# A change to a kernel

A Trainium2 kernel in raw Bass. Each change is traced through the code before it is run; then its result is given, and at the end why.

## The inputs

From the reference program:

~~~python
D_MODEL = 1024
BATCH = 1
SEQ = 512
DEPTH = 1
RMS_EPS = 1e-6
HG_HEADS = 4
HG_DK = 128
HG_DV = 128
HG_WIDTH = 512
HG_CHUNK = 64
RW_HEADS = 8
RW_HEAD = 64
RW_WIDTH = 512
RW_DECAY_LORA = 64
RW_AAA_LORA = 64
RW_GATE_LORA = 128
RW_GN_EPS = 64e-5
RW_COLS = 1792
IN_WIDTHS = (512, 512, 512, 512, 1792, 1024, 1024)
IN_COLS = 5888
PK_HEADS = 8
PK_DIM = 128
PK_HALF = 64
N_KEYS = 128
N_EXPERTS = 16384
PK_TOPK = 16
PEER_BLOCK = 128
PLE_DIM = 256
kernel_name = "hgrn2_rwkv7_peer_hybrid_block"
_drawn_inputs = setup_inputs
def setup_inputs(seed: int = 0) -> dict:
    key = jax.random.key(seed)
    ks = jax.random.split(key, 32)
    f32 = jnp.float32
    def nrm(k, shape, scale):
        return jax.random.normal(k, shape, f32) * scale
    def gain(k, shape):
        return 1.0 + 0.02 * jax.random.normal(k, shape, f32)
    return {
        "x": nrm(ks[0], (BATCH, SEQ, D_MODEL), 1.0),
        "p": nrm(ks[1], (DEPTH, BATCH, SEQ, PLE_DIM), 1.0),
        "norm_mix_w": gain(ks[2], (DEPTH, D_MODEL)),
        "w_in": nrm(ks[3], (DEPTH, D_MODEL, IN_COLS), D_MODEL ** -0.5),
        "hg_lb": nrm(ks[4], (DEPTH + 1, HG_WIDTH), 0.1),
        "hg_norm_w": gain(ks[5], (DEPTH, HG_WIDTH)),
        "rw_mu": jax.random.uniform(ks[6], (DEPTH, RW_COLS), f32),
        "rw_w0": jax.random.uniform(ks[7], (DEPTH, RW_WIDTH), f32, minval=-5.5, maxval=-0.5),
        "rw_w2": nrm(ks[8], (DEPTH, RW_DECAY_LORA, RW_WIDTH), 0.1),
        "rw_a0": nrm(ks[9], (DEPTH, RW_WIDTH), 0.1),
        "rw_a2": nrm(ks[10], (DEPTH, RW_AAA_LORA, RW_WIDTH), 0.1),
        "rw_g2": nrm(ks[11], (DEPTH, RW_GATE_LORA, RW_WIDTH), RW_GATE_LORA ** -0.5),
        "rw_k_k": 0.85 + nrm(ks[12], (DEPTH, RW_WIDTH), 0.02),
        "rw_k_a": gain(ks[13], (DEPTH, RW_WIDTH)),
        "rw_r_k": nrm(ks[14], (DEPTH, RW_WIDTH), 0.1),
        "rw_ln_w": gain(ks[15], (DEPTH, RW_WIDTH)),
        "rw_ln_b": nrm(ks[16], (DEPTH, RW_WIDTH), 0.02),
        "w_branch_hg": nrm(ks[17], (DEPTH, HG_WIDTH, D_MODEL), HG_WIDTH ** -0.5),
        "w_branch_rw": nrm(ks[18], (DEPTH, RW_WIDTH, D_MODEL), RW_WIDTH ** -0.5),
        "w_out": nrm(ks[19], (DEPTH, D_MODEL, D_MODEL), D_MODEL ** -0.5),
        "norm_ffn_w": gain(ks[20], (DEPTH, D_MODEL)),
        "peer_wq": nrm(ks[21], (DEPTH, D_MODEL, PK_HEADS * PK_DIM), D_MODEL ** -0.5),
        "peer_keys": nrm(ks[22], (DEPTH, 2, N_KEYS, PK_HALF), PK_HALF ** -0.5),
        "peer_u": nrm(ks[23], (DEPTH, N_EXPERTS, D_MODEL), D_MODEL ** -0.5),
        "peer_v": nrm(ks[24], (DEPTH, N_EXPERTS, D_MODEL), PK_HEADS ** -0.5),
        "norm_ple_w": gain(ks[25], (DEPTH, D_MODEL)),
        "ple_proj": nrm(ks[26], (DEPTH, PLE_DIM, D_MODEL), PLE_DIM ** -0.5),
        "ple_gate": nrm(ks[27], (DEPTH, D_MODEL, D_MODEL), D_MODEL ** -0.5),
        "final_norm_w": gain(ks[28], (D_MODEL,)),
    }
def setup_inputs(seed=0):
    import zlib
    import numpy as np
    out = dict(_drawn_inputs(seed))
    spreads = {}
    factors = {'hg_lb': 5.641,
     'hg_norm_w': 43.839,
     'rw_w2': 2.951,
     'rw_a0': 2.946,
     'rw_k_k': 126.347,
     'rw_k_a': 4.35,
     'rw_ln_w': 50.81,
     'rw_ln_b': 54.07,
     'norm_ple_w': 200.0,
     'final_norm_w': 20.478,
     'norm_ffn_w': 16.422}
    for name, (base, spread) in spreads.items():
        noise = np.random.default_rng([zlib.crc32(name.encode()), seed]).standard_normal(out[name].shape)
        drawn = base * np.exp(spread * noise) if base else spread * noise
        out[name] = __import__('jax').numpy.asarray(drawn.astype(out[name].dtype))
    for name, factor in factors.items():
        out[name] = (out[name] * factor).astype(out[name].dtype)
    return out
~~~

## The kernel

This version passes the check below. Parts that the changes do not touch are left out, as marked.

~~~python
from contextlib import ExitStack
import concourse.bass as bass
from concourse import mybir
F32 = mybir.dt.float32
I32 = mybir.dt.int32
U32 = mybir.dt.uint32
ALU = mybir.AluOpType
ACT = mybir.ActivationFunctionType
AX = mybir.AxisListType
P = 128
SEQ = 512
D = 1024
KD = D // P
NB = SEQ // P
EPS = 1e-6
GN_EPS = 64e-5
HG_HEADS = 4
RW_HEADS = 8
PAIRS = RW_HEADS // 2
RH = 64
LEVELS = [64, 32, 16, 8, 4, 2, 1]
STRIP = 256
RING = 3
PK_HEADS = 8
N_KEYS = 128
TOPK = 16
PLE = 256
CAND = [TOPK // (i + 1) for i in range(TOPK)]
N_CAND = sum(CAND)
EXP_HALF = 0.6065306597126334
# ... lines 31 to 36 stand in the diff
for _name, _n in [("norm_mix", 8), ("mu", 14), ("w0", 4), ("a0", 4), ("k_k", 4), ("k_a", 4), ("r_k", 4),
                  ("ln_w", 4), ("ln_b", 4), ("lb0", 4), ("lb1", 4), ("hg_norm", 4), ("norm_ple", 8)]:
    COLS[_name] = (_at, _n)
    _at += _n
N_COLS = _at
RW_STRIPS = [14, 10, 11, 8, 9, 12, 13]
FEATURE_STRIPS = RW_STRIPS + [0, 1, 2, 3, 6, 7]
TOKEN_STRIPS = [4, 5]
GATE_STRIPS = list(range(15, 23))
class Link:
    def __init__(self, eng, sem):
        self.eng, self.sem, self.n = eng, sem, 0
    def __call__(self, ins):
        ins.then_inc(self.sem, 1)
        self.n += 1
        self.eng.wait_ge(self.sem, self.n)
    def restart(self):
        self.eng.sem_clear(self.sem)
        self.n = 0
class Core:
    def __init__(self, nc, ctx):
        self.nc, self.phase_sems = nc, []
        self.const = ctx.enter_context(nc.sbuf_tensor("const", [P, 3072], F32))
        self.arena = ctx.enter_context(nc.sbuf_tensor("arena", [P, 97 * SLOT], F32))
        self.bank = [ctx.enter_context(nc.psum_tensor(f"bank{i}", [P, 512], F32)) for i in range(8)]
        at = 0
        def const(n):
            nonlocal at
            at += n
            return self.const[:, at - n:at]
        self.ident = const(P)
        self.ones_pair = const(P)
        self.ones_full = const(P)
        self.mask_t = const(len(LEVELS) * P).rearrange("p (l t) -> p l t", t=P)
        self.mask_n = const(len(LEVELS) * P).rearrange("p (l t) -> p l t", t=P)
        self.causal = const(2 * P).rearrange("p (a t) -> p a t", a=2)
        self.masks = self.const[:, 0:at]
        self.cols = const(N_COLS)
        self.lb = const(4)
        self.one_minus_lb = const(4)
        self.one_minus_ka = const(4)
        self.iota_cand = const(N_CAND)
        self.stats = const(64)
        self.zero_col = const(1)
    def sem(self, name):
        self.phase_sems.append(self.nc.alloc_semaphore(name=name))
        return self.phase_sems[-1]
    def end_phase(self):
# ... lines 85 to 99 left out
def make_constants(core, gp, made):
# ... lines 101 to 107 left out
    did(gp.affine_select(out=core.ident, in_=core.ident, pattern=[[-1, P]], compare_op=ALU.not_equal, fill=1.0,
# ... lines 109 to 119 left out
        for mask, half, lo in ((core.mask_t, 1, 0), (core.mask_n, 0, n_)):
# ... lines 121 to 126 left out
    did(gp.iota(core.iota_cand, pattern=[[1, N_CAND]], base=0, channel_multiplier=0,
                allow_small_or_imprecise_dtypes=True))
    assert n == N_CONSTANTS
def project(core, x, w_in_strips, params, w2, a2, g2):
    nc = core.nc
    m = mixer_inputs(core)
    bank = core.bank
# ... lines 134 to 186 left out
    with nc.Block() as block:
# ... lines 188 to 202 left out
        def _(pe):
# ... lines 204 to 206 left out
            for dk in range(KD):
                for b in range(NB):
                    if dk >= 2 and b == 0:
                        pe.wait_ge(h_ready, dk - 1)
                    ins = pe.transpose(bank[6 + dk % 2][:, b * P:(b + 1) * P], xs[:, b, dk * P:(dk + 1) * P], core.ident)
                ins.then_inc(turned, 1)
            pe.wait_ge(h_ready, KD)
            def strips(i, count):
                for s in range(count):
                    pe.wait_ge(strip_loaded[s], 16 * (i + 1))
                    for half in range(2):
                        tile = 2 * s + half
                        if not (isinstance(i, int) and i == 0):
# ... lines 220 to 256 left out
        def _(act):
# ... lines 258 to 264 left out
            for b in (0, 2):
                act.activation(xs[:, b, :], x_in[:, b, :], ACT.Copy, scale=rstd[:, b:b + 1]).then_inc(scaled_a, 1)
            act.wait_ge(loaded_p, 48)
            for dk in range(KD):
                act.wait_ge(turned, dk + 1)
                act.activation(m["h_t"][:, dk, :], bank[6 + dk % 2][:], ACT.Copy,
# ... lines 271 to 274 left out
            def take_rw(t):
# ... lines 276 to 278 left out
                act.activation(raw[t % 2][:, 1:SEQ + 1], bank[t % 6][:], ACT.Copy).then_inc(cols_taken, 1)
# ... lines 280 to 305 left out
            for j in range(12):
# ... lines 307 to 313 left out
                if not 4 <= j < 8:
                    dest = m["hq"][:, j, :] if j < 4 else m["hgo"][:, j - 8, :]
                    ins = act.activation(dest, bank[t % 6][:], ACT.Copy)
# ... lines 317 to 319 left out
            for t in range(n_feature, n_feature + 2 * NB):
                act.wait_ge(cols_ready, t + 1)
                s, b = divmod(t - n_feature, NB)
                act.activation(m["vh"][:, b, s * STRIP:(s + 1) * STRIP], bank[t % 6][:, 0:STRIP],
                               ACT.Copy).then_inc(cols_taken, 1)
        @block.vector
        def _(v):
# ... lines 327 to 337 left out
            v.tensor_scalar(mean, ssq, 1.0 / D, EPS, ALU.mult, ALU.add).then_inc(ms_ready, 1)
# ... lines 339 to 352 left out
            link(v.tensor_tensor(top, lb_t[:, 2, :], lb_t[:, 3, :], ALU.add))
            link(v.reciprocal(lb_t[:, 0, :], top))
            link(v.tensor_tensor(core.lb, lb_t[:, 2, :], lb_t[:, 0, :], ALU.mult))
            v.tensor_scalar(core.one_minus_lb, core.lb, -1.0, 1.0, ALU.mult, ALU.add)
            at, n = COLS["k_a"]
            link(v.tensor_scalar(core.one_minus_ka, core.cols[:, at:at + n], -1.0, 1.0, ALU.mult, ALU.add))
            def mix_shift(t):
# ... lines 360 to 362 left out
                v.scalar_tensor_tensor(out=dest, in0=diff[:, 0, :], scalar=core.col("mu", c),
                                       in1=raw[t % 2][:, 1:SEQ + 1], op0=ALU.mult, op1=ALU.add).then_inc(mixed, 1)
# ... lines 365 to 372 left out
            for j in range(PAIRS):
# ... lines 374 to 376 left out
                v.tensor_tensor_scan(m["cum"][:, j, :], chunk_ones, m["ld"][:, j, :], 0.0, ALU.mult, ALU.add)
            def finish_kk(j):
                a, k, kk = m["nb"][:, j, :], m["k"][:, j, :], m["kk"][:, j, :]
                v.wait_ge(lora_taken, 2 * j + 2)
                link(v.tensor_scalar(ka[:, 0, :], a, core.col("k_a", j), core.one_minus_ka[:, j:j + 1], ALU.mult, ALU.add))
# ... lines 382 to 391 left out
            for j in range(12):
# ... lines 393 to 399 left out
                elif j < 8:
                    h = j - 4
                    v.tensor_scalar(m["hcum"][:, h, :], sig[:, j % 2, :], core.one_minus_lb[:, h:h + 1],
                                    core.lb[:, h:h + 1], ALU.mult, ALU.add).then_inc(hg_used, 1)
                    v.wait_ge(hg_used, j + 1)
                    v.tensor_scalar(m["hk"][:, h, :], m["hcum"][:, h, :], -1.0, 1.0, ALU.mult,
                                    ALU.add).then_inc(f_ready, 1)
# ... lines 407 to 411 left out
            for h in range(HG_HEADS):
                ins = v.tensor_tensor_scan(m["hcum"][:, h, :], chunk_ones, ln_f[:, h, :], 0.0, ALU.mult, ALU.add)
            link(ins)
def mix(core):
    nc = core.nc
    m = mixer_inputs(core)
    bank = core.bank
# ... lines 419 to 461 left out
    with nc.Block() as block:
# ... lines 463 to 468 left out
        def _(act):
            act.wait_ge(first_state, 1)
            act.nop().then_inc(act_end, 1)
            with act.Fori(0, NB) as c:
# ... lines 473 to 476 left out
                act.activation(v_stage, m["v"][:, :, now], ACT.Copy).then_inc(s["staged"], 1)
                act.activation(v_h, m["vh"][:, bass.ds(c, 1), :], ACT.Copy)
                act.activation(k_stage, m["hk"][:, :, now], ACT.Copy).then_inc(s["staged"], 1)
# ... lines 480 to 488 left out
                act.activation(v_tok, heads_of(bank[6]), ACT.Copy).then_inc(s["tok_taken"], 1)
# ... lines 490 to 494 left out
                act.activation(k_tok, heads_of(bank[7]), ACT.Copy).then_inc(s["tok_taken"], 1)
                act.wait_ge(s["tok_ready"], after("tok_ready", c, 3))
                act.activation(b_tok, heads_of(bank[6]), ACT.Copy).then_inc(s["tok_taken"], 1)
                level_exp(2)
                act.wait_ge(s["tok_ready"], after("tok_ready", c, 4))
                act.activation(k_tok_h, heads_of(bank[7]), ACT.Copy).then_inc(s["tok_taken"], 1)
                for b in range(2):
                    act.wait_ge(s["x_first"], after("x_first", c, b + 1))
                    act.activation(x_n[:, 4 * b:4 * b + 4, :], heads_of(bank[head_bank["z"][b]]),
                                   ACT.Copy).then_inc(s["x_first_taken"], 1)
                for i in range(n_inv):
                    for b in range(2):
                        act.wait_ge(inv_y[b], c * n_inv + i + 1)
                        act.activation(y_sb[:, b], heads_of(bank[head_bank["y"][b]]),
                                       ACT.Copy).then_inc(inv_y_taken[b], 1)
# ... lines 510 to 512 left out
                for e in range(2):
                    ins = act.activation(rhs[:, 4 * e:4 * e + 4, :],
                                         bank[(2, 5)[e]][:, 0:PAIRS * RH].rearrange("p (j v) -> p j v", v=RH), ACT.Copy)
                ins.then_inc(s["rhs_taken"], 1)
                act.wait_ge(s["u_ready"], after("u_ready", c, 1))
                act.activation(u, bank[3][:].rearrange("p (h v) -> p h v", v=RH), ACT.Copy).then_inc(s["u_taken"], 1)
                act.wait_ge(s["hg_out"], after("hg_out", c, 1))
                act.activation(m["hq"][:, :, now], heads_of(bank[0]), ACT.Copy)
                act.wait_ge(s["out_ready"], after("out_ready", c, 1))
                act.activation(m["ld"][:, :, now], heads_of(bank[4]), ACT.Copy).then_inc(act_end, 1)
        @block.vector
        def _(v):
            link = Link(v, vector_link)
            v.wait_ge(first_state, 1)
            v.nop().then_inc(dve_end, 1)
            with v.Fori(0, NB) as c:
# ... lines 529 to 570 left out
                for j in range(PAIRS):
# ... lines 572 to 578 left out
                    if j == 0:
                        v.wait_ge(s["hg_scores"], after("hg_scores", c, 1))
                        v.tensor_tensor(att_t, heads_of(bank[0]), core.ident.unsqueeze(1).to_broadcast([P, HG_HEADS, P]),
                                        ALU.mult).then_inc(s["hg_att"], 1)
                    if j % 2 == 1:
# ... lines 584 to 587 left out
                        v.tensor_tensor(x_t[:, heads, :], x_t[:, heads, :],
                                        core.ident.unsqueeze(1).to_broadcast([P, 4, P]), ALU.add).then_inc(s["xt_first"], 1)
# ... lines 590 to 607 left out
                for h in range(HG_HEADS):
                    v.scalar_tensor_tensor(out=state_h[:, h, :], in0=state_h[:, h, :], scalar=e_inter[:, h, P - 1:P],
                                           in1=heads_of(bank[1])[:, h, :], op0=ALU.mult, op1=ALU.add)
                v.wait_ge(s["state_ready"], after("state_ready", c, 1))
                link(v.tensor_tensor(state, state_0, bank[6][:, 0:PAIRS * RH].rearrange("p (j v) -> p j v", v=RH), ALU.add))
# ... lines 613 to 615 left out
        def _(pe):
            pe.wait_ge(first_state, 1)
            pe.nop().then_inc(pe_end, 1)
            with pe.Fori(0, NB) as c:
# ... lines 620 to 623 left out
                def turn(src, to):
                    for j in range(4):
                        ins = pe.transpose(bank[to][:, j * P:(j + 1) * P], src[:, j, :], core.ident)
# ... lines 627 to 658 left out
                for b in range(2):
# ... lines 660 to 662 left out
                    for j in range(4):
                        ins = pe.transpose(bank[head_bank["z"][b]][:, j * P:(j + 1) * P], x_t[:, 4 * b + j, :], core.ident)
# ... lines 665 to 734 left out
                pe.nop().then_inc(pe_end, 1)
def finish(core, x, w_in_strips, g2, w_branch_hg, w_branch_rw, w_out, norm_ffn, wq):
    nc = core.nc
    m = mixer_inputs(core)
    bank = core.bank
# ... lines 740 to 748 left out
    x2 = core.slots(41, 8, D)[:, X2_AT[0], :]
# ... lines 750 to 787 left out
    with nc.Block() as block:
        @block.sync
        def _(sp):
# ... lines 791 to 804 left out
            sp.dma_start(x2, x[0:P, :]).then_inc(x_loaded, 16)
# ... lines 806 to 808 left out
        def _(pe):
# ... lines 810 to 853 left out
            for half in range(2):
                for k in range(4):
                    dk = 4 * half + k
                    ins = pe.transpose(bank[6 + half][:, k * P:(k + 1) * P], h_tok[:, dk * P:(dk + 1) * P], core.ident)
# ... lines 858 to 871 left out
        def _(act):
            act.wait_ge(g2_loaded, 16)
            act.nop().then_inc(gates_taken, 4)
            with act.Fori(0, PAIRS) as j:
                one = bass.ds(j, 1)
                act.wait_ge(y_done, j + 1)
                act.activation(g2_now, g2_all[:, bass.ds(j * P, P)], ACT.Copy).then_inc(g2_staged, 1)
# ... lines 879 to 893 left out
            act.activation(junk, x2, ACT.Square, accum_out=ssq).then_inc(squares, 1)
            act.wait_ge(ms_ready, 1)
            act.activation(root, mean, ACT.Sqrt).then_inc(x2_rooted, 1)
            for half in range(2):
                act.wait_ge(turned, half + 1)
                act.activation(h_t[:, 4 * half:4 * half + 4, :], bank[6 + half][:].rearrange("p (k t) -> p k t", t=P),
                               ACT.Copy).then_inc(turned_taken, 1)
            for h in range(PK_HEADS):
                act.wait_ge(q_ready, h + 1)
                act.activation(q_t[:, h, :], bank[h % 2][:, 0:P], ACT.Copy).then_inc(turned_taken, 1)
        @block.vector
        def _(v):
            link = Link(v, v_link)
            v.nop().then_inc(y_done, 1)
            with v.Fori(0, PAIRS) as j:
# ... lines 909 to 916 left out
                v.scalar_tensor_tensor(out=yc, in0=bank[4][:], scalar=-1.0 / RH, in1=y, op0=ALU.mult,
                                       op1=ALU.add).then_inc(centred, 1)
                v.wait_ge(o_sum, j + 1)
                v.tensor_scalar(o_root, bank[7][:], 1.0 / P, EPS, ALU.mult, ALU.add).then_inc(rooting, 1)
# ... lines 921 to 923 left out
                v.tensor_scalar(y_root, bank[4][:], 1.0 / RH, GN_EPS, ALU.mult, ALU.add).then_inc(rooting, 1)
# ... lines 925 to 927 left out
                link(v.tensor_scalar(out, yc, col("ln_w"), col("ln_b"), ALU.mult, ALU.add))
                link(v.tensor_tensor(out, out, rk, ALU.add))
# ... lines 930 to 937 left out
            for t in range(KD):
# ... lines 939 to 943 left out
                v.tensor_tensor(merged[:, t, :], gates_0[:, t, :], gates_0[:, KD + t, :], ALU.add).then_inc(merged_ready, 1)
            v.wait_ge(x_loaded, 16)
            for half in range(2):
                v.wait_ge(out_ready, half + 1)
                part = x2[:, half * 512:(half + 1) * 512]
                v.tensor_tensor(part, part, bank[4 + half][:], ALU.add).then_inc(x2_ready, 1)
            v.wait_ge(squares, 1)
            v.tensor_scalar(mean, ssq, 1.0 / D, EPS, ALU.mult, ALU.add).then_inc(ms_ready, 1)
# ... lines 952 to 954 left out
            v.scalar_tensor_tensor(out=h_tok, in0=x2, scalar=rstd, in1=norm_row, op0=ALU.mult,
                                   op1=ALU.mult).then_inc(h_ready, 1)
def experts(core, x, w_out, wq, keys_t, u_emb, v_emb, ple_gate, ple_proj, p_in, final_norm, out):
    nc = core.nc
    bank = core.bank
    m = mixer_inputs(core)
    turns = NB * PK_HEADS // 2
    per_block = PK_HEADS // 2
    picks = 2 * TOPK
    depth = 8
    diags = 4
    uses = picks // depth
    x2, h_tok, q_t = core.slots(41, 8, D), core.slots(33, 8, D), core.slots(49, 8)
    u_ring, v_ring = core.slots(0, 16, D), core.slots(57, 16, D)
# ... lines 969 to 972 left out
    diag = core.slots(31, 1, P)
    onehot = core.arena[:, 91 * SLOT:91 * SLOT + picks * N_CAND]
# ... lines 975 to 997 left out
        ap = core.arena[:, at:at + n]
        at += n
        if dt != F32:
            ap = ap.bitcast(dt)
        return ap if len(shape) == 1 else ap.rearrange("p (a b) -> p a b", b=shape[1])
    top, top_i, top_f = small(4, TOPK), small(4, TOPK, dt=U32), small(4, TOPK)
    cand, cand_id, cand_rest = small(2, N_CAND), small(2, N_CAND), small(2, N_CAND)
    best, best_i, best_f = small(2, TOPK), small(2, TOPK, dt=U32), small(2, TOPK)
    ids_f, shifted, weight = small(picks), small(2, TOPK), small(2, TOPK)
    total, inverse = small(2), small(2)
    gate_next, gate_now = small(2, TOPK), small(2, TOPK)
    ids = small(2, picks, dt=U32)
    dots, gelu, coef = small(2, TOPK), small(2, TOPK), small(2, TOPK)
    assert at <= 31 * SLOT
    keys_zero = core.sem("keys_zeroed")
    keys_loaded = core.sem("keys_loaded")
    ple_loaded = core.sem("ple_weights_loaded")
    u_loaded = [core.sem(f"u_row_loaded{i}") for i in range(depth)]
    v_loaded = [core.sem(f"v_row_loaded{i}") for i in range(depth)]
    u_used = core.sem("u_row_used")
    v_used = core.sem("v_row_used")
    q_staged = core.sem("query_staged")
    sc_ready = core.sem("key_scores_ready")
    sc_taken = core.sem("key_scores_taken")
    ids_ready = core.sem("ids_ready")
    shift_ready = core.sem("best_scores_shifted")
    exp_ready = core.sem("best_scores_exp")
    gelu_ready = core.sem("gelu_ready")
    coef_ready = core.sem("coefficients_ready")
    diag_ready = core.sem("diagonal_ready")
    acc_taken = core.sem("sum_taken")
    v_link = core.sem("experts_vector_link")
    carrier = core.sem("experts_gpsimd_wait_carrier")
    carrier_v = core.sem("experts_vector_wait_carrier")
    carrier_a = core.sem("experts_scalar_wait_carrier")
    branch_ready = core.sem("others_branch_ready")
    branch_used = core.sem("others_branch_used")
    merged_ready = core.sem("others_merged_ready")
    w_out_loaded = [core.sem(f"others_w_out_loaded{i}") for i in range(4)]
    wq_loaded = [core.sem(f"others_wq_loaded{i}") for i in range(4)]
    x_loaded = core.sem("others_x_loaded")
    out_ready = core.sem("others_w_out_summed")
    x2_ready = core.sem("others_x2_ready")
    squares = core.sem("others_squares_summed")
    ms_ready = core.sem("others_mean_squares_ready")
    rooted = core.sem("others_rooted")
    h_ready = core.sem("others_input_ready")
    turned = core.sem("others_input_turned")
# ... lines 1046 to 1051 stand in the diff
    end_ms = core.sem("end_mean_square_ready")
    end_rooted = core.sem("end_rooted")
    end_rstd_ready = core.sem("end_rstd_ready")
    end_turned = core.sem("end_inputs_turned")
    end_turned_taken = core.sem("end_inputs_turned_taken")
    end_gate = core.sem("end_gate_summed")
    end_proj = core.sem("end_proj_summed")
    end_gated = core.sem("end_gated")
# ... lines 1060 to 1065 stand in the diff
        return {5: (0, 1), 6: (2, 3, 4), 7: (5, 6, 7)}.get(q, ())
    with nc.Block() as block:
        @block.sync
        def _(sp):
            sp.wait_ge(keys_zero, 1)
            for c in range(2):
                sp.dma_start(keys[RH * c:RH * (c + 1), c * N_KEYS:(c + 1) * N_KEYS], keys_t[c]).then_inc(keys_loaded, 16)
            for i in range(4):
                sp.wait_ge(branch_ready, 4 * (i + 1))
                sp.dma_start(piece[i], w_out.rearrange("(k p) n -> p k n", p=P)[:, :, i * STRIP:(i + 1) * STRIP],
                             ).then_inc(w_out_loaded[i], 16)
            sp.wait_ge(merged_ready, KD)
            sp.dma_start(x_others, x[P:, :].rearrange("(b p) d -> p b d", p=P)).then_inc(x_loaded, 16)
            for i in range(4):
                sp.wait_ge(out_ready, 3 * (i + 1))
                sp.dma_start(piece[i], wq.rearrange("(k p) n -> p k n", p=P)[:, :, i * STRIP:(i + 1) * STRIP],
                             ).then_inc(wq_loaded[i], 16)
            sp.wait_ge(q_ready, PK_HEADS)
            sp.dma_start(ple_gate_sb, ple_gate.rearrange("(k p) n -> p k n", p=P)).then_inc(ple_loaded, 16)
            sp.dma_start(ple_proj_sb, ple_proj.rearrange("(k p) n -> p k n", p=P)).then_inc(ple_loaded, 16)
            sp.dma_start(p_sb, p_in.rearrange("(b p) d -> p b d", p=P)).then_inc(ple_loaded, 16)
            sp.dma_start(final_row, final_norm.partition_broadcast(P)).then_inc(ple_loaded, 16)
            for b in range(NB):
                sp.wait_ge(end_y, b + 1)
                sp.dma_start(out[b * P:(b + 1) * P, :], y_all[:, b, :]).then_inc(stored, 16)
            sp.wait_ge(stored, 16 * NB)
        @block.gpsimd
        def _(gp):
            gp.memset(keys, 0.0).then_inc(keys_zero, 1)
            def gather(n, parity, half):
                for table, ring, loaded, used in ((u_emb, u_ring, u_loaded, u_used), (v_emb, v_ring, v_loaded, v_used)):
                    for k in range(half * TOPK, (half + 1) * TOPK):
                        gp.wait_ge(used, picks * n + k + 1)
                        gp.sem_inc(carrier, 1)
                        gp.indirect_dma_start(ring[:, k % depth, :], None, table,
                                              bass.IndirectOffsetOnAxis(ap=ids[:, parity, k:k + 1], axis=0),
                                              ).then_inc(loaded[k % depth], 16)
            with gp.Fori(0, turns, 2) as n:
                for parity in range(2):
                    gp.wait_ge(ids_ready, n + parity + 1)
                    gp.sem_inc(carrier, 1)
                    gather(n + parity, parity, 0)
                    gather(n + parity, parity, 1)
        @block.tensor
        def _(pe):
            pe.nop().then_inc(v_used, depth)
            pe.wait_ge(keys_loaded, 32)
            def key_scores(n):
# ... lines 1114 to 1139 left out
            def turn_input(i):
# ... lines 1141 to 1145 left out
                for k in range(4):
                    dk = 4 * (i % 2) + k
                    ins = pe.transpose(bank[3 + i % 2][:, k * P:(k + 1) * P], h_tok[:, 1 + i // 2, dk * P:(dk + 1) * P],
                                       core.ident)
                ins.then_inc(turned, 1)
            def queries(h):
                if h == 0:
                    pe.wait_ge(turned_taken, 6)
                if h >= 2:
                    pe.wait_ge(q_taken, h - 1)
                if h % 2 == 0:
                    pe.wait_ge(wq_loaded[h // 2], 16)
                for k in range(KD):
                    ins = pe.matmul(bank[5 + h % 2][:, 0:SEQ - P], piece[h // 2][:, k, (h % 2) * P:(h % 2 + 1) * P],
                                    h_t[:, k, others], start=(k == 0), stop=(k == KD - 1))
                ins.then_inc(q_ready, 1)
            def rest_of_finish(q):
                if q < 2:
                    for t in range(4 * q, 4 * q + 4):
                        branches(t)
                for i in out_parts(q):
                    output(i)
                if q == 5:
                    for i in range(6):
                        turn_input(i)
                for h in query_heads(q):
                    queries(h)
            def end_inputs(b):
                pe.wait_ge(end_staged, b + 1)
                pe.wait_ge(end_free, b + 1)
                for k in range(2):
                    ins = pe.transpose(bank[7][:, k * P:(k + 1) * P], p_now[:, k * P:(k + 1) * P], core.ident)
                ins.then_inc(end_turned, 1)
                for half in range(2):
                    for k in range(4):
                        dk = 4 * half + k
                        ins = pe.transpose(bank[3 + half][:, k * P:(k + 1) * P], x_now[:, dk * P:(dk + 1) * P], core.ident)
                    ins.then_inc(end_turned, 1)
                pe.wait_ge(ple_loaded, 64)
                for half in range(2):
                    for k in range(KD):
                        if half == 0 and k % 4 == 0:
                            pe.wait_ge(end_turned_taken, 3 * b + 2 + k // 4)
                        ins = pe.matmul(bank[5 + half][:], x_t[:, k, :], ple_gate_sb[:, k, half * 512:(half + 1) * 512],
                                        start=(k == 0), stop=(k == KD - 1))
                    ins.then_inc(end_gate, 1)
            def end_projection(b):
                pe.wait_ge(end_turned_taken, 3 * b + 3)
                for half in range(2):
                    for k in range(2):
                        ins = pe.matmul(bank[(7, 3)[half]][:], p_t[:, k, :], ple_proj_sb[:, k, half * 512:(half + 1) * 512],
                                        start=(k == 0), stop=(k == 1))
                    ins.then_inc(end_proj, 1)
            def turn(n, more, ends=None):
# ... lines 1200 to 1205 stand in the diff
                    if ends is not None and k == 0:
                        end_inputs(ends)
                    if ends is not None and k == TOPK:
# ... lines 1209 to 1219 stand in the diff
                turn(n, True)
            def block_turns(g, last):
                for i in range(per_block):
                    turn(per_block * g + i, not (last and i == per_block - 1), g - 1 if i == 1 else None)
            with pe.Fori(1, NB - 1) as g:
                block_turns(g, False)
            block_turns(NB - 1, True)
            end_inputs(NB - 1)
            end_projection(NB - 1)
        @block.scalar
        def _(act):
            def stage_query(n):
                act.wait_ge(sc_ready, n)
                block_, pair = n // per_block, n % per_block
                act.activation(q_now, q_t[:, bass.ds(2 * pair, 2), bass.ds(block_ * P, P)], ACT.Copy).then_inc(q_staged, 1)
            def head(n, half):
                act.wait_ge(u_used, depth + picks * n + TOPK * (half + 1))
# ... lines 1237 to 1244 stand in the diff
                act.activation(weight, shifted, ACT.Exp).then_inc(exp_ready, 1)
            def root_rest():
                act.wait_ge(ms_ready, 1)
                act.activation(root, mean, ACT.Sqrt).then_inc(rooted, 1)
            def rest_of_finish(q):
                if q == 5:
                    for i in range(6):
                        act.wait_ge(turned, i + 1)
                        b = 1 + i // 2
                        act.activation(h_t[:, 4 * (i % 2):4 * (i % 2) + 4, b * P:(b + 1) * P],
                                       bank[3 + i % 2][:].rearrange("p (k t) -> p k t", t=P), ACT.Copy).then_inc(turned_taken, 1)
                for h in query_heads(q):
                    act.wait_ge(q_ready, h + 1)
                    act.activation(q_t[:, h, others], bank[5 + h % 2][:, 0:SEQ - P], ACT.Copy).then_inc(q_taken, 1)
            stage_query(0)
            softmax_exp(0)
            for n in range(per_block):
                if n == per_block - 1:
                    act.wait_ge(q_taken, 2)
                stage_query(n + 1)
                rest_of_finish(2 * n)
                head(n, 0)
                if 2 * n == 4:
                    root_rest()
                softmax_exp(n + 1)
                rest_of_finish(2 * n + 1)
                head(n, 1)
            act.wait_ge(q_taken, PK_HEADS)
            def end_inputs(b):
                act.wait_ge(ple_loaded, 64)
                act.wait_ge(acc_taken, per_block * (b + 1))
                act.wait_ge(end_free, b + 1)
                act.sem_inc(carrier_a, 1)
                x_b = x2[:, bass.ds((b + X2_AT[0]) % NB, 1), :]
                act.activation(p_now, p_sb[:, bass.ds(b, 1), :], ACT.Copy)
                act.activation(x_now, x_b, ACT.Copy).then_inc(end_staged, 1)
                act.activation(y_all[:, bass.ds(b, 1), :], x_b, ACT.Square, accum_out=end_ssq).then_inc(end_squared, 1)
                act.wait_ge(end_turned, 3 * b + 1)
                act.activation(p_t, bank[7][:, 0:2 * P].rearrange("p (k t) -> p k t", t=P), ACT.Copy).then_inc(end_turned_taken, 1)
                for half in range(2):
                    act.wait_ge(end_turned, 3 * b + 2 + half)
                    for k in range(4):
                        dk = 4 * half + k
                        ins = act.activation(x_t[:, dk, :], bank[3 + half][:, k * P:(k + 1) * P], ACT.Copy,
                                             scale=core.col("norm_ple", dk))
                    ins.then_inc(end_turned_taken, 1)
                act.wait_ge(end_ms, 2 * b + 1)
                act.activation(end_root, end_mean, ACT.Sqrt).then_inc(end_rooted, 1)
# ... lines 1293 to 1298 left out
            def end_norm(b):
# ... lines 1300 to 1302 left out
                act.activation(y_all[:, bass.ds(b, 1), :], x2[:, bass.ds((b + X2_AT[0]) % NB, 1), :], ACT.Square,
# ... lines 1304 to 1306 left out
            def block_turns(g, last):
                for i in range(per_block):
                    n = per_block * g + i
                    more = not (last and i == per_block - 1)
# ... lines 1311 to 1329 left out
        def _(v):
            link = Link(v, v_link)
            v.nop().then_inc(u_used, depth)
            v.nop().then_inc(end_free, 1)
            def select(n):
# ... lines 1335 to 1355 left out
                for i in range(8):
                    w = CAND[i]
                    v.tensor_tensor(cand[:, :, to:to + w], scores_[:, :, 0, i:i + 1].to_broadcast([P, 2, w]),
                                    scores_[:, :, 1, 0:w], ALU.add)
                    v.scalar_tensor_tensor(out=cand_id[:, :, to:to + w], in0=index_[:, :, 0, i:i + 1].to_broadcast([P, 2, w]),
                                           scalar=float(N_KEYS), in1=index_[:, :, 1, 0:w], op0=ALU.mult, op1=ALU.add)
                    to += w
                v.tensor_tensor(cand[:, :, to:], scores_[:, :, 0, 8:16], scores_[:, :, 1, 0:1].to_broadcast([P, 2, 8]), ALU.add)
                link(v.scalar_tensor_tensor(out=cand_id[:, :, to:], in0=index_[:, :, 0, 8:16], scalar=float(N_KEYS),
                                            in1=index_[:, :, 1, 0:1].to_broadcast([P, 2, 8]), op0=ALU.mult, op1=ALU.add))
# ... lines 1366 to 1378 left out
                v.tensor_tensor(shifted, best, best[:, :, 0:1].to_broadcast([P, 2, TOPK]), ALU.subtract).then_inc(shift_ready, 1)
                link(v.tensor_copy(best_f, best_i))
                hot = onehot.rearrange("p (k c) -> p k c", c=N_CAND)
                link(v.tensor_tensor(hot, best_f.rearrange("p h k -> p (h k)").unsqueeze(2).to_broadcast([P, picks, N_CAND]),
                                     core.iota_cand.unsqueeze(1).to_broadcast([P, picks, N_CAND]), ALU.is_equal))
                hot4 = onehot.rearrange("p (h k c) -> p h k c", h=2, c=N_CAND)
                link(v.tensor_tensor(hot4, hot4, cand_id.unsqueeze(2).to_broadcast([P, 2, TOPK, N_CAND]), ALU.mult))
                link(v.tensor_reduce(ids_f, hot, AX.X, ALU.add))
                v.tensor_copy(ids[:, bass.ds(n % 2, 1), :], ids_f).then_inc(ids_ready, 1)
            def softmax_rest(n):
                v.wait_ge(exp_ready, n + 1)
                link(v.tensor_reduce(total, weight, AX.X, ALU.add))
                link(v.reciprocal(inverse, total))
                link(v.tensor_tensor(gate_next, weight, inverse.unsqueeze(2).to_broadcast([P, 2, TOPK]), ALU.mult))
            def merge(t):
# ... lines 1394 to 1398 left out
                v.tensor_tensor(merged[:, t, :], gates[:, t, :], gates[:, KD + t, :], ALU.add).then_inc(merged_ready, 1)
            def residual(i):
# ... lines 1401 to 1404 left out
                v.tensor_tensor(part, part, bank[3 + i % 4][:, 0:STRIP], ALU.add).then_inc(x2_ready, 1)
            def mean_squares():
# ... lines 1407 to 1411 left out
                v.tensor_scalar(mean, mean, 1.0 / D, EPS, ALU.mult, ALU.add).then_inc(ms_ready, 1)
# ... lines 1413 to 1424 left out
            def take_sum(n):
                for half in range(2):
                    v.wait_ge(v_used, depth + picks * (n + 1))
                    at = (n // per_block + X2_AT[0]) % NB
                    part = x2[:, bass.ds(at, 1), half * 512:(half + 1) * 512]
                    ins = v.tensor_tensor(part, part, bank[half][:], ALU.add)
                ins.then_inc(acc_taken, 1)
                v.wait_ge(acc_taken, n + 1)
                v.sem_inc(carrier_v, 1)
            def end_mean_square(b, i):
                v.wait_ge(end_squared, 2 * b + i + 1)
                v.tensor_scalar((end_mean, mean_3)[i], (end_ssq, ssq_3)[i], 1.0 / D, EPS, ALU.mult, ALU.add).then_inc(end_ms, 1)
            def end_reciprocal(b, i):
                v.wait_ge(end_rooted, 2 * b + i + 1)
                v.reciprocal((end_rstd, rstd_3)[i], (end_root, root_3)[i]).then_inc(end_rstd_ready, 1)
            def end_x_half(b, half):
                cols = slice(half * 512, (half + 1) * 512)
                v.wait_ge(end_gated, 2 * b + half + 1)
                v.wait_ge(end_proj, 2 * b + half + 1)
                link(v.tensor_tensor(x_now[:, cols], x_now[:, cols], bank[(7, 3)[half]][:], ALU.mult))
                x_b = x2[:, bass.ds((b + X2_AT[0]) % NB, 1), cols]
                v.tensor_tensor(x_b, x_b, x_now[:, cols], ALU.add).then_inc(end_x, 1)
            def end_output(b):
                v.wait_ge(end_rstd_ready, 2 * b + 2)
                v.scalar_tensor_tensor(out=y_all[:, bass.ds(b, 1), :], in0=x2[:, bass.ds((b + X2_AT[0]) % NB, 1), :],
                                       scalar=rstd_3, in1=final_row, op0=ALU.mult, op1=ALU.mult).then_inc(end_y, 1)
            def end_step(b, q, k):
                if (q, k) == (2, 5):
                    end_mean_square(b, 0)
                if (q, k) == (2, 11):
                    end_reciprocal(b, 0)
                if q == 3 and k in (11, 13):
                    end_x_half(b, (k - 11) // 2)
                if (q, k) == (3, 15):
                    v.wait_ge(end_x, 2 * b + 2)
                    v.sem_inc(end_free, 1)
                if (q, k) == (4, 5):
                    end_mean_square(b, 1)
                if (q, k) == (4, 11):
                    end_reciprocal(b, 1)
                if (q, k) == (4, 13):
                    end_output(b)
            def dot_products(n, half, i=None, b=None):
                h = h_tok[:, bass.ds(n // per_block, 1), :]
                for k in range(half * TOPK, (half + 1) * TOPK):
                    v.wait_ge(u_loaded[k % depth], 16 * (uses * n + k // depth + 1))
                    row = u_ring[:, k % depth, :]
                    v.scalar_tensor_tensor(out=row, in0=row, scalar=1.0, in1=h, op0=ALU.mult, op1=ALU.mult,
                                           accum_out=dots[:, half, k % TOPK:k % TOPK + 1]).then_inc(u_used, 1)
                    if isinstance(n, int) and n < per_block:
                        rest_of_finish(2 * n + half, k % TOPK)
                    if k == 9 and not (isinstance(n, int) and n == 0):
                        take_sum(n - 1)
                    if i in (1, 2):
                        end_step(b, 2 * i + half, k % TOPK)
# ... lines 1480 to 1485 stand in the diff
                link(v.tensor_copy(gate_now, gate_next))
                dot_products(n, 0, i, b)
                coefficients(n, 0)
                norms = isinstance(n, int) and n == 2
                if norms:
                    mean_squares()
                if more:
# ... lines 1493 to 1502 stand in the diff
            link.restart()
            for n in range(per_block):
                turn(n, True)
            def block_turns(g, last):
                for i in range(per_block):
                    turn(per_block * g + i, not (last and i == per_block - 1), i, g - 1)
            with v.Fori(1, NB - 1) as g:
                block_turns(g, False)
            block_turns(NB - 1, True)
            take_sum(turns - 1)
            b = NB - 1
            end_mean_square(b, 0)
            end_reciprocal(b, 0)
            end_x_half(b, 0)
            end_x_half(b, 1)
            end_mean_square(b, 1)
            end_reciprocal(b, 1)
            end_output(b)
def hybrid_block(nc, x, strips, params, w2, a2, g2, w_branch_hg, w_branch_rw, w_out, norm_ffn, wq, keys_t, u_emb, v_emb,
                 ple_gate, ple_proj, p_in, final_norm, out):
    with ExitStack() as ctx:
        core = Core(nc, ctx)
        project(core, x, strips, params, w2, a2, g2)
        core.end_phase()
        mix(core)
        finish(core, x, strips, g2, w_branch_hg, w_branch_rw, w_out, norm_ffn, wq)
        experts(core, x, w_out, wq, keys_t, u_emb, v_emb, ple_gate, ple_proj, p_in, final_norm, out)
def kernel(**inputs):
    import numpy as np
    import concourse.bacc as bacc
    from concourse.bass_utils import run_bass_kernel_spmd
    a = {name: np.asarray(value) for name, value in inputs.items()}
    vectors = [a["norm_mix_w"], a["rw_mu"], a["rw_w0"], a["rw_a0"], a["rw_k_k"], a["rw_k_a"], a["rw_r_k"], a["rw_ln_w"],
               a["rw_ln_b"], a["hg_lb"][0], a["hg_lb"][1], a["hg_norm_w"], a["norm_ple_w"]]
    arrays = {
        "x": a["x"][0],
        "w_in_strips": a["w_in"][0].reshape(KD, P, -1, STRIP).transpose(2, 1, 0, 3),
        "params": np.concatenate([vector.reshape(-1, P).T for vector in vectors], axis=1),
        "w2": a["rw_w2"][0], "a2": a["rw_a2"][0], "g2": a["rw_g2"][0],
        "w_branch_hg": a["w_branch_hg"][0], "w_branch_rw": a["w_branch_rw"][0], "w_out": a["w_out"][0],
        "norm_ffn": a["norm_ffn_w"][0], "wq": a["peer_wq"][0], "keys_t": a["peer_keys"][0].transpose(0, 2, 1),
        "u_emb": a["peer_u"][0], "v_emb": a["peer_v"][0], "ple_gate": a["ple_gate"][0], "ple_proj": a["ple_proj"][0],
        "p_in": a["p"][0, 0], "final_norm": a["final_norm_w"],
    }
    arrays = {name: np.ascontiguousarray(value) for name, value in arrays.items()}
    nc = bacc.Bacc("TRN2", target_bir_lowering=False, num_devices=1)
    args = [nc.dram_tensor(name, value.shape, mybir.dt.from_np(value.dtype), kind="ExternalInput").ap()
# ... lines 1550 to 1554 left out
~~~

## The check

Each version is built for the chip and then run in the instruction-level simulator with its race detector on. The run must end, and the outputs must be finite and agree with the reference within bounds. A version can fail by a data race, a semaphore race, a deadlock, NaN or inf, wrong values, a read of memory that it has not written, or a refusal by the build. The simulator fills memory that was never written with NaN and refuses most reads of bytes that still belong to an earlier tile. The race detector takes semaphore waits and drains, with what follows from them, as order. Queue order serves between TensorE's matmuls and transposes, except in the row-tile case below; on another engine it does not order a compute instruction's write after an earlier compute instruction's read, whatever the distance. It also counts as data races, when nothing orders them, two engines on one PSUM bank and 32-partition quadrant, reads included; two matmuls from different row tiles of one tiling mode into one bank and quadrant; and two Pool instructions in which different Q7 cores both read or both write the same 16 partitions, the cores being counted from each operand's start partition. A wait on an engine's compute instruction covers its earlier compute instructions. Most reads of SBUF or PSUM bytes last written under another tensor's name are refused, padding included.

## Change 1, to the kernel above

~~~diff
--- before.py
+++ after.py
@@ -31,6 +31,7 @@
 LOWEST = -3.0e38
 N_CONSTANTS = 9 + 6 * len(LEVELS)
 SLOT = 512
+VECTOR_ROWS = [9, 11, 13, 15, 17, 19, 21, 23, 25, 27, 29, 31]
 X2_AT = [3, 0, 1, 2]
 COLS = {}
 _at = 0
@@ -1046,6 +1047,7 @@
     turned_taken = core.sem("others_input_turned_taken")
     q_ready = core.sem("others_queries_ready")
     q_taken = core.sem("others_queries_taken")
+    v_added = core.sem("v_row_added_by_vector")
     end_free = core.sem("end_buffers_free")
     end_staged = core.sem("end_inputs_staged")
     end_squared = core.sem("end_squares_summed")
@@ -1060,6 +1062,17 @@
     end_x = core.sem("end_x_ready")
     end_y = core.sem("end_output_ready")
     stored = core.sem("end_output_stored")
+    def vector_sums(n, k):
+        return isinstance(n, int) and n < per_block and k in VECTOR_ROWS
+    def tensor_rows(n):
+        return [k for k in range(picks) if not vector_sums(n, k)]
+    def diagonal(n, k):
+        return tensor_rows(n).index(k)
+    def diagonals_before(n):
+        few = picks - len(VECTOR_ROWS)
+        return few * n if isinstance(n, int) and n < per_block else picks * n - (picks - few) * per_block
+    def vector_count(n, k):
+        return len(VECTOR_ROWS) * n + sum(row <= k for row in VECTOR_ROWS)
     def out_parts(q):
         return {2: range(0, 5), 3: range(5, 10), 4: range(10, 12)}.get(q, ())
     def query_heads(q):
@@ -1200,6 +1213,7 @@
                 if more:
                     key_scores(n + 1)
                 first_block = isinstance(n, int) and n < per_block
+                last_row = tensor_rows(n)[-1]
                 for k in range(picks):
                     if first_block and k % TOPK == 0:
                         rest_of_finish(2 * n + k // TOPK)
@@ -1209,11 +1223,17 @@
                         end_projection(ends)
                     if k == 0 and not (isinstance(n, int) and n == 0):
                         pe.wait_ge(acc_taken, n)
+                    if vector_sums(n, k):
+                        pe.wait_ge(v_added, vector_count(n, k))
+                        if k < last_row:
+                            pe.wait_ge(diag_ready, diagonals_before(n) + diagonal(n, k + 1) + 1)
+                        pe.nop().then_inc(v_used, 1)
+                        continue
                     pe.wait_ge(v_loaded[k % depth], 16 * (uses * n + k // depth + 1))
-                    pe.wait_ge(diag_ready, picks * n + k + 1)
+                    pe.wait_ge(diag_ready, diagonals_before(n) + diagonal(n, k) + 1)
                     for half in range(2):
-                        ins = pe.matmul(bank[half][:], diag[:, k % diags, :], v_ring[:, k % depth, half * 512:(half + 1) * 512],
-                                        start=(k == 0), stop=(k == picks - 1))
+                        ins = pe.matmul(bank[half][:], diag[:, diagonal(n, k) % diags, :], v_ring[:, k % depth, half * 512:(half + 1) * 512],
+                                        start=(k == 0), stop=(k == last_row))
                     ins.then_inc(v_used, 1)
             key_scores(0)
             for n in range(per_block):
@@ -1237,8 +1257,14 @@
                 act.activation(gelu[:, half, :], dots[:, half, :], ACT.Gelu).then_inc(gelu_ready, 1)
                 act.wait_ge(coef_ready, 2 * n + half + 1)
                 for k in range(TOPK * half, TOPK * (half + 1)):
-                    act.wait_ge(v_used, depth + picks * n + k - diags + 1)
-                    act.activation(diag[:, k % diags, :], core.ident, ACT.Copy,
+                    if vector_sums(n, k):
+                        continue
+                    d = diagonal(n, k)
+                    if d >= diags:
+                        act.wait_ge(v_used, depth + picks * n + tensor_rows(n)[d - diags] + 1)
+                    elif not (isinstance(n, int) and n == 0):
+                        act.wait_ge(v_used, depth + picks * (n - 1) + tensor_rows(n - 1)[d - diags] + 1)
+                    act.activation(diag[:, d % diags, :], core.ident, ACT.Copy,
                                    scale=coef[:, half, k % TOPK:k % TOPK + 1]).then_inc(diag_ready, 1)
             def softmax_exp(n):
                 act.wait_ge(shift_ready, n + 1)
@@ -1480,6 +1506,17 @@
             def coefficients(n, half):
                 v.wait_ge(gelu_ready, 2 * n + half + 1)
                 v.tensor_tensor(coef[:, half, :], gelu[:, half, :], gate_now[:, half, :], ALU.mult).then_inc(coef_ready, 1)
+            def add_rows(n, half):
+                if not any(vector_sums(n, k) for k in range(TOPK * half, TOPK * (half + 1))):
+                    return
+                v.wait_ge(coef_ready, 2 * n + half + 1)
+                for k in range(TOPK * half, TOPK * (half + 1)):
+                    if vector_sums(n, k):
+                        v.wait_ge(v_loaded[k % depth], 16 * (uses * n + k // depth + 1))
+                        x_b = x2[:, X2_AT[0], :]
+                        v.scalar_tensor_tensor(out=x_b, in0=v_ring[:, k % depth, :], scalar=coef[:, half, k % TOPK:k % TOPK + 1],
+                                               in1=x_b, op0=ALU.mult, op1=ALU.add).then_inc(v_added, 1)
+                        v.wait_ge(v_added, vector_count(n, k))
             def turn(n, more, i=None, b=None):
                 if not (isinstance(n, int) and n == 0):
                     v.wait_ge(coef_ready, 2 * n)
@@ -1493,10 +1530,12 @@
                     select(n + 1)
                 if norms:
                     normed()
+                add_rows(n, 0)
                 dot_products(n, 1, i, b)
                 coefficients(n, 1)
                 if more:
                     softmax_rest(n + 1)
+                add_rows(n, 1)
                 link.restart()
             select(0)
             softmax_rest(0)
~~~

### Trace

1. Hunks in order.
 - `VECTOR_ROWS`: twelve odd rows, 9 to 31.
 - New semaphore `v_added`.
 - Helpers `vector_sums`, `tensor_rows`, `diagonal`, `diagonals_before`, `vector_count`: index arithmetic for `diag`, `diag_ready` and `v_added`.
 - TensorE `turn`: vector rows wait on `v_added` and `diag_ready`, then a `nop` increments `v_used`; the other rows use compact diagonal numbers on banks 0 and 1.
 - ScalarE `head`: skips vector rows; new `v_used` waits protect `diag`.
 - VectorE `add_rows`: reads `v_ring` and `coef`, updates `x2[:, 3, :]`, increments `v_added`; called after `select`/`normed` and after `softmax_rest`.

2. Helper counts. For n in 0..3, `tensor_rows(n)` is 0..8, then 10, 12, ..., 30: 9 + 11 = 20 rows. `diagonals_before(1)` = 20, `(2)` = 40, `(3)` = 60. For n = 4 it gives 32*4 - 12*4 = 80 = 4*20, and for n = 5 it gives 112 = 80 + 32. `vector_count(0, 9)` = 1, `(0, 31)` = 12, `(1, 9)` = 13, `(3, 31)` = 48. For a loop value of n, `vector_sums` is False, so every row goes to TensorE. The totals agree.

3. Diagonal reuse. Row 16 has d = 12 and slot 0; ScalarE waits for `tensor_rows(n)[8]` = row 8, whose matmul last read slot 0. Row 0 of turn 1 has d = 0; it waits for `tensor_rows(0)[-4]` = row 24 of turn 0, the 17th diagonal, d = 16, slot 0. Since 20 and 32 both divide by 4, slots line up between turns. At n = 4, `tensor_rows(n - 1)` with n - 1 = 3 again gives row 24, threshold 8 + 96 + 25 = 129. When n is a loop value, the list has 32 rows and index -4 gives 28. At g = 1, n = 4 the expression inside the Fori would name row 28, stricter than row 24, and satisfied by the previous turn. The slot numbering holds.

4. New VectorE operands. `v_ring` and `x2` are float32 in SBUF and `coef[:, half, j:j+1]` is a [P, 1] scalar. `v.wait_ge(coef_ready, 2 * n + half + 1)` covers the coefficient write; the `v_loaded` wait covers the row, filled by the gather. For row 9 of turn 0, slot 1, the threshold is 16 * (0 + 1 + 1) = 32, the second gather into slot 1. Each update of `x2` is followed by a `v_added` wait, so the next read-modify-write is ordered. These operands are legal, and x2 was written in `finish`.

5. Does the `nop` on TensorE announce too much? It increments `v_used` directly behind matmul rows. The Trainium skill's PSUM page says a sequencer `nop` waits only for earlier instructions to be dispatched, so its increment can precede the completion of row 8. `pe.wait_ge(diag_ready, ...)` for row k + 1 proves only that the row four diagonals back was used. On the chip this is an exposure: gather and ScalarE thresholds count these increments. The check, however, says a wait on an engine's compute instruction covers its earlier compute instructions, and how it places a `nop` is not printed. It stays possible, not certain.

6. Can the look-ahead wait close a cycle? For k = 9 the wait is for row 10, d = 9, produced in `head(n, 0)` after row tensor_rows[5] = 5. That row is already issued; no cycle. Rows 11 and 13 likewise. Row 15 is different: k + 1 = 16 belongs to half 1, so its diagonal comes from `head(n, 1)`.

7. Row 15 in turn n = 2, with numbers. `vector_sums(2, 15)` is True and 15 < `last_row` = 30. TensorE waits for `diag_ready` >= 40 + 12 + 1 = 53. At the end of `head(2, 0)` ScalarE has made 40 + 12 = 52 (rows 0..8, 10, 12, 14). Increment 53 is the first one in `head(2, 1)`.

8. What stands before `head(2, 1)` on ScalarE? The printed loop runs `head(n, 0)`, `root_rest()`, `softmax_exp(n + 1)`, `rest_of_finish(2 * n + 1)`, `head(n, 1)`. With n = 2 that is `rest_of_finish(5)`, which does `act.wait_ge(turned, i + 1)` for i = 0..5. Who increments `turned`? TensorE, in `turn_input(i)`, called from its own `rest_of_finish(q)` under `if q == 5`. That call is made by `if first_block and k % TOPK == 0: rest_of_finish(2 * n + k // TOPK)`, so q = 5 happens at k = 16 of turn 2.

9. Closing the circle. TensorE at k = 15 waits for diagonal 53 before it reaches k = 16. ScalarE waits for `turned` >= 1 before it can make diagonal 53. `turned` starts at zero and its only printed increments lie behind TensorE's wait. Could some earlier call supply it? `rest_of_finish` runs once per q with `q == 5` only here; none does. Before the change, the wait for row 16's diagonal stood after `rest_of_finish(5)` at k = 16, so TensorE could feed ScalarE first.

10. Earlier turns have the same shape through VectorE. `head(n, 1)` waits for `u_used` of all sixteen half-1 dot products, and these run `rest_of_finish(2 * n + half, k % TOPK)`, whose `merge` and `residual` calls probably need TensorE's part 1 or 3. Their wait lines are left out, so an earlier stop at n = 0 or 1 is likely but unproved. Turn 2 needs none of them.

11. The rest of the slot traffic is free of cycles: row 15's gather needs only row 7 used, and row 31's needs row 23, which VectorE adds before it asks for row 31.

12. Weighing. The `nop` ordering is a schedule-dependent exposure that the check may not count. The circular wait between TensorE at row 15 and ScalarE in `rest_of_finish(5)` holds on every schedule, at turn 2 at the latest. The forecast is that the run stops in the first block with both engines waiting.

Verdict before the run: it deadlocks (chance of passing: 3 in 100).

### Result

The version failed with a semaphore race.

~~~text
SemaphoreRace: PE (I-3568) increments semaphore 195:v_row_used from 17 to 18 and is not ordered after Activation (I-5820)'s wait for it >= 15, which can be met by PE (I-3557) (incremented it to 15) and also by this update: on hardware the wait may pass after either.
~~~

## Trying a fix

Step 5 names it: row 9's `nop` (17 to 18) can overtake row 6's matmul (15), whose count guards row 12's diagonal; the look-ahead proves only row 5 done. The repair must order each `nop` after all earlier increments, and drop the look-ahead, which steps 7 to 9 show deadlocking.

~~~diff
--- before.py
+++ after.py
@@ -1226,6 +1226,5 @@
                     if vector_sums(n, k):
                         pe.wait_ge(v_added, vector_count(n, k))
-                        if k < last_row:
-                            pe.wait_ge(diag_ready, diagonals_before(n) + diagonal(n, k + 1) + 1)
+                        pe.wait_ge(v_used, depth + picks * n + k)
                         pe.nop().then_inc(v_used, 1)
                         continue
~~~

Before row k the count is exactly `depth + picks * n + k`, so the new wait places every earlier increment before the `nop`. Row 9 waits for 17. ScalarE, the gathers and `take_sum` then see no early count. The wait needs only issued rows, and without the look-ahead TensorE reaches `rest_of_finish(5)`. The remaining risk is a fault in left-out lines hidden until now; the printed arithmetic and buffer orders appear sound. Chance of passing: 88 in 100.

The patched version passed the check.

The run confirms that the patched version passes, so the hidden fault that the forecast allowed for did not appear; it was not run on a chip. The patch cures the fault: each `nop` follows completed matmuls. It keeps all twelve vector rows, but gives up issuing past such a row while the matmul before it still runs. Replacing the look-ahead also removes the cycle of steps 7 to 9, which no run tested alone. No other printed place needs mending.

## Why change 1 failed

The deciding rule is in the Trainium skill's PSUM page: a `nop` waits for the dispatch of earlier instructions, not for their completion. Before the change each row's own matmul carried its `v_used` increment, and matmuls complete in program order. On a chip an early count could let ScalarE overwrite a diagonal that a matmul still needs, and it weakens the gather's protection of `v_ring` too.

The trace in hindsight. Step 5 held the cause and let it go: "It stays possible, not certain". It stretched "a wait on an engine's compute instruction covers its earlier compute instructions" towards an increment that a `nop` makes, and it did not compare the row that the look-ahead proves used with the row that ScalarE's next wait names. That comparison in turn 0 shows an unordered pair, which a race detector can report whatever the timing.

Step 12 then ranked turn 2's cycle above it, although the `nop` of row 9 comes in turn 0. The cycle of steps 7 to 9 does follow from the printed lines: `diag_ready` >= 53 at row 15 against 52 made, with `turned` supplied only at k = 16. The run stopped at the race and never showed it.

Step 3 says n = 4 "again gives row 24", then names row 28. Inside the Fori only row 28 is right, and its threshold is 133, not 129.

To carry over. When a nop increments a semaphore that engine instructions also increment, find which of those instructions are proven complete before the nop. For each wait that does not count the nop's increment but could be met by it in place of one that it counts, that increment must be ordered after the wait or after the increments that the wait counts. Where neither holds for such a wait, even by one row, it is a race, and the check can report it before a deadlock of a later turn is reached.
